# A change to a kernel

A Trainium2 kernel in raw Bass. Each change is traced through the code before it is run; then its result is given, and at the end why.

## The inputs

From the reference program:

~~~python
D_MODEL = 1024
BATCH = 1
SEQ = 1024
DEPTH = 1
CHUNK = 64
HEAD_DIM = 64
A_HEADS = 8
A_KV_HEADS = 2
A_GROUP = A_HEADS // A_KV_HEADS
WINDOW = 128
WINDOW_CHUNKS = WINDOW // CHUNK
BAND = WINDOW_CHUNKS * CHUNK
B_HEADS = 4
B_V_DIM = 2 * HEAD_DIM
Q_BLOCK = 128
A_Q = A_HEADS * HEAD_DIM
A_KV = A_KV_HEADS * HEAD_DIM
B_QK = B_HEADS * 2 * HEAD_DIM
B_V = B_HEADS * B_V_DIM
D_MIX = A_Q + B_V
D_IN = A_Q + 2 * A_KV + 2 * B_QK + B_V
SPLITS = [A_Q, A_Q + A_KV, A_Q + 2 * A_KV, A_Q + 2 * A_KV + B_QK, A_Q + 2 * A_KV + 2 * B_QK]
N_BUCKETS = 32
MAX_DISTANCE = 128
D_FF = 2816
CONV_WIDTH = 3
D_PLE = 256
NEG_INF = -1e30
EPS = 1e-6
kernel_name = 'hybrid_swa_sink_diffattn_convffn_block'
_drawn_inputs = setup_inputs
def setup_inputs(seed: int = 0) -> dict:
    key = jax.random.key(seed)
    ks = jax.random.split(key, 20)
    f32 = jnp.float32
    nrm = lambda k, shp, sc: jax.random.normal(k, shp, f32) * sc
    return {
        'x': nrm(ks[0], (BATCH, SEQ, D_MODEL), 1.0),
        'p': nrm(ks[1], (DEPTH, BATCH, SEQ, D_PLE), 1.0),
        'w_in': nrm(ks[2], (DEPTH, D_MODEL, D_IN), D_MODEL ** -0.5),
        'w_out': nrm(ks[3], (DEPTH, D_MIX, D_MODEL), D_MIX ** -0.5),
        'sinks': nrm(ks[4], (DEPTH, A_HEADS), 0.5),
        'lambda_q': nrm(ks[5], (DEPTH, 2, HEAD_DIM), 0.1),
        'lambda_k': nrm(ks[6], (DEPTH, 2, HEAD_DIM), 0.1),
        'subln_gain': 1.0 + nrm(ks[7], (DEPTH, B_V_DIM), 0.02),
        'rel_bias': nrm(ks[8], (N_BUCKETS, A_HEADS + B_HEADS), 0.5),
        'norm_mix': 1.0 + nrm(ks[9], (DEPTH, D_MODEL), 0.02),
        'norm_ffn': 1.0 + nrm(ks[10], (DEPTH, D_MODEL), 0.02),
        'norm_ple': 1.0 + nrm(ks[11], (DEPTH, D_MODEL), 0.02),
        'w_ffn_in': nrm(ks[12], (DEPTH, D_MODEL, 2 * D_FF), D_MODEL ** -0.5),
        'conv_w': nrm(ks[13], (DEPTH, CONV_WIDTH, D_FF), CONV_WIDTH ** -0.5),
        'conv_b': nrm(ks[14], (DEPTH, D_FF), 0.01),
        'w_ffn_out': nrm(ks[15], (DEPTH, D_FF, D_MODEL), D_FF ** -0.5),
        'w_ple': nrm(ks[16], (DEPTH, D_PLE, D_MODEL), D_PLE ** -0.5),
        'w_ple_gate': nrm(ks[17], (DEPTH, D_MODEL, D_MODEL), D_MODEL ** -0.5),
        'norm_final': 1.0 + nrm(ks[18], (D_MODEL,), 0.02),
    }
def setup_inputs(seed=0):
    import zlib
    import numpy as np
    out = dict(_drawn_inputs(seed))
    spreads = {}
    factors = {'sinks': 64.0,
     'subln_gain': 5.159,
     'norm_mix': 2.819,
     'norm_ffn': 4.352,
     'norm_ple': 64.0,
     'conv_b': 25.338,
     'norm_final': 8.444}
    for name, (base, spread) in spreads.items():
        noise = np.random.default_rng([zlib.crc32(name.encode()), seed]).standard_normal(out[name].shape)
        drawn = base * np.exp(spread * noise) if base else spread * noise
        out[name] = __import__('jax').numpy.asarray(drawn.astype(out[name].dtype))
    for name, factor in factors.items():
        out[name] = (out[name] * factor).astype(out[name].dtype)
    return out
~~~

## The kernel

This version passes the check below. Parts that the changes do not touch are left out, as marked.

~~~python
import math
from contextlib import ExitStack
import numpy as np
import concourse.bass as bass
from concourse import mybir
F32 = mybir.dt.float32
F32R = mybir.dt.float32r
ALU = mybir.AluOpType
ACT = mybir.ActivationFunctionType
AX = mybir.AxisListType
P = 128
D = 1024
SEQ = 1024
KD = D // P
NT = SEQ // P
# ... lines 16 to 29 left out
HALF = 512
# ... lines 31 to 48 left out
def build(nc, x, p, w_in, w_out, sinks, lambda_q, lambda_k, subln_gain, rel_bias, norm_mix, norm_ffn,
# ... lines 50 to 61 left out
    first = ExitStack()
    act_t = sb(first, "act_t", [P, 2, KD, SEQ], F32R)
    first.close()
    act_f = sb(ctx, "act_f", [P, 2 * KD * SEQ])
    ident = sb(ctx, "ident", [P, P])
# ... lines 67 to 72 left out
    ps = ctx.enter_context(nc.psum_tensor("ps", [P, 8, HALF], F32))
# ... lines 74 to 115 left out
    xs = sb(late, "xs", [P, 2, D])
    g_ffn = sb(late, "g_ffn", [P, D])
    conv = sb(late, "conv", [P, D])
    gel = sb(late, "gel", [P, D])
    more = sb(late, "more", [P, 2 * D + HALF], F32R)
    a_buf = sb(late, "a_buf", [P, D + 8])
# ... lines 122 to 124 left out
    hx = sb(other, "hx", [P, NT, D], F32R)
# ... lines 126 to 131 left out
    def wo(k, part):
        if k < 2:
            return act_t[:, part, 2 + k, :]
        at = {4: (0, 1), 5: (2, 3), 6: (4, 5), 2: (11, 12), 3: (13, 14), 7: (10, 15)}[k][part] * D
        return wbuf[:, at:at + D]
    HALF_X = slice(0, HALF), slice(HALF, SEQ)
    t4x = wbuf[:, 6 * D:10 * D].rearrange("p (j n) -> p j n", j=4)
# ... lines 139 to 147 left out
    def w_there(eng, f, gate):
        s = 2 * (f % 2) + gate
        eng.wait_ge(raw_loaded[s] if s < 3 else S.gffn_in, (48, 48, 32, 16)[s] + 16 * (f // 2 + 1))
    def blk_there(eng, q, n):
        eng.wait_ge(wv_loaded[q], (16 if q < 5 else 0) + 16 * n)
    def s_tmp(n, f):
        if f == 0 and n <= 2:
            return gel[:, HALF_X[n - 1]]
        return xs[:, (n - 1) // 2, HALF_X[(n - 1) % 2]]
    def u_buf(f):
        return wbuf_f[:, (10 + f % 2) * D:(11 + f % 2) * D]
    def su_buf(n):
# ... lines 160 to 166 stand in the diff
    NPROD = len(order)
    nth = {o: i for i, o in enumerate(order)}
    NQ = NF // 2
    NSTEP = 7 * NQ
    NFILL = NPROD + 2 * NSTEP
# ... lines 172 to 178 left out
    misc = [conv[:, 0:HALF], conv[:, HALF:D], gel[:, 0:HALF], gel[:, HALF:D], a_buf[:, 0:HALF]]
# ... lines 180 to 184 left out
    B_RES = (1, 3, 4, 1, 5, 2, 3)
# ... lines 186 to 192 left out
    def wp_raw(k):
        return wbuf_f[:, (6 + KP + k) * D:(7 + KP + k) * D]
    def banks(r):
        return group_bank[r % 2]
# ... lines 197 to 206 stand in the diff
    g_ple, g_fin = g_ffn, raw[:, 2, :]
    p_in = xs[:, 1, :].rearrange("p (s n) -> p s n", s=2)
    u_ops = nc.dram_tensor("u_ops", (7, NQ, P, HALF), F32).ap()
    h_mem = nc.dram_tensor("h_mem", (NT, P, D), F32).ap()
    names = """a_stored ident_ready cols_in cols_t onehot_in brow_t brow_ready brow_out bias_in consts_in
    consts_ready consts_scaled gain_in sq0 ms0 pow0 xs0_ready tr0 xhi0 xlo0 wv_hi wv_lo vproj vhi vlo vshift
    w_loaded w_hi w_lo unit_done unit_hi unit_lo
    a_scores a_logits a_exp a_probs a_turned a_thi a_tlo a_pv a_ohi a_olo
    b_scores b_max b_exp b_diff b_turned b_thi b_tlo b_pv b_part b_sum b_sq b_y b_yturned b_yhi b_ylo
    wo_hi wo_lo mix_c mix_45 mix_23 c_done c_added oproj h_mid sq1 ms1 pow1 xs1_ready tr1 xhi1 xlo1 gffn_in o_row
    t_tok t3_tok op_hi op_lo prod s1 s2 s3 s4 p1_out u2 u4 tap0 c11 c12 c21 c22 conv_done gelu_done
    u_ready su u_st pad_zero t_low h_fin wp_in wg_hi wg_lo gple_in gfin_in sq2 ms2 pow2 xs2_ready tr2 xhi2 xlo2 gate_done pp_done
    sig_done gated h_new sq3 ms3 pow3 o_ready o_stored dve_self act_self pool_self""".split()
    for n in names:
        sem(n)
    S = type("S", (), sems)
    def ring(name, n):
        return [ctx.enter_context(nc.semaphore(f"{name}{k}")) for k in range(n)]
# ... lines 225 to 251 left out
        at = 5 * HALF + P * ((n - 1) % NT + 1 if n <= NBS else 0) + P * (m - turned_with(n)[0])
# ... lines 253 to 257 left out
        first = sum(2 if m % NT < 4 else 1 for m in range(C_FROM, min(n, NBS))) + (n - NBS if n > NBS else 0)
# ... lines 259 to 264 left out
    O_ROWS = (4, 5, 6, 7, 2, 3)
    WO_ORDER = (0, 1) + O_ROWS
    WO_SPLITS = {20: (0,), 21: (1,), 25: (2,), 26: (3,), NBS + 1: (4,), NBS + 2: (5,), NBS + 3: (6,), NBS + 4: (7,)}
    def mix_dst(m, part):
# ... lines 269 to 271 left out
        return act_t[:, part, 4 + hh, i * P:(i + 1) * P]
# ... lines 273 to 276 left out
    def tile_dst(j, half, part):
        sl = slice(HALF * half, HALF * (half + 1))
        if j == 0:
            return k_a[:, part, sl]
# ... lines 281 to 283 left out
        return qk[:, st % 2, u, part, sl]
    def unit_src(u):
        src = ps[:, unit_bank(u), :]
        return src.rearrange("p (c q) -> p c q", q=CHUNK) if 1 <= u // 2 <= 4 else src
# ... lines 288 to 300 left out
        at = (n // NT * HD * 8 + l) * SEQ + n % NT * P
        return bass.AP(mix_a.tensor, mix_a.offset + at, [[8 * SEQ, HD], [2 * SEQ, 4], [1, P]])
    def mix_a_in(st, ge):
        at = (st * HD * 8 + 2 * ge) * SEQ
# ... lines 305 to 307 left out
    def _(sp):
# ... lines 309 to 379 left out
        def mix_a_back(kt, done):
            for e in range(2):
                sp.dma_start(bits(act_t[HD * e:HD * e + HD, :, kt, :]), mix_a_in(kt % 2, 2 * (kt // 2) + e)).then_inc(done, 16)
# ... lines 383 to 388 left out
        def load_wo(j):
            k = WO_ORDER[j]
            if j >= 3:
                sp.wait_ge(S.wo_lo, j - 2)
# ... lines 393 to 418 left out
        sp.wait_ge(S.c_done, 2 * NT)
# ... lines 420 to 422 left out
        sp.dma_start(g_ffn[:, :], row(norm_ffn, D)).then_inc(S.gffn_in, 16)
# ... lines 424 to 429 left out
        def load_g(f):
            if f >= 2:
                sp.wait_ge(S.s1, f - 1)
                sp.wait_ge(S.op_lo, nth[4, f - 2] + 1)
            sp.dma_start(w_tile(f, 1).rearrange("p (k n) -> p k n", k=KD), w_fi[:, :, DFF + f * P:DFF + (f + 1) * P]
                         ).then_inc(S.gffn_in if f % 2 else raw_loaded[1], 16)
# ... lines 436 to 454 left out
        sp.wait_ge(S.wo_lo, KD)
# ... lines 456 to 458 left out
        for i in range(NT):
            sp.wait_ge(S.h_mid, i + 1)
            sp.dma_start(h_mem[O_TILE[i]], h[:, O_TILE[i], :]).then_inc(x_again[O_TILE[i]], 16)
        sp.wait_ge(S.xs1_ready, NT)
# ... lines 463 to 468 left out
        def load_u(s):
            r, q = s // NQ, s % NQ
            if s >= 4:
                sp.wait_ge(S.op_lo, NPROD + 2 * (s - 4) + 1)
# ... lines 473 to 484 left out
        sp.wait_ge(S.op_lo, nth[4, NF - 2] + 1)
# ... lines 486 to 502 left out
        for s in range(8, NSTEP):
# ... lines 504 to 530 left out
            if s >= 5 * NQ + 4 and s < 5 * NQ + 4 + KD:
                r = s - 5 * NQ - 4
                if r == 0:
                    sp.wait_ge(S.op_lo, NPROD + 2 * 5 * NQ)
                    sp.wait_ge(S.t_low, 4 * NQ)
                sp.dma_start(wg_raw(r), w_ple_gate[r * P:(r + 1) * P, :]).then_inc(wv_loaded[r], 16)
        sp.wait_ge(S.op_lo, NPROD + 2 * (6 * NQ + 8))
# ... lines 538 to 558 left out
    def _(pool):
        nc.gpsimd.memset(ident[:, :], 0.0).then_inc(S.pool_self, 1)
        nc.gpsimd.memset(stat[:, 63:64], -0.5).then_inc(S.pool_self, 1)
        pool.wait_ge(S.pool_self, 2)
        nc.gpsimd.affine_select(out=ident[:, :], in_=ident[:, :], compare_op=ALU.not_equal, fill=1.0, base=0,
                                pattern=[[-1, P]], channel_multiplier=1).then_inc(S.ident_ready, 1)
        def power(src, dst, ready, done, n):
            pool.wait_ge(ready, n + 1)
            nc.gpsimd.tensor_tensor(dst, src, stat[:, 63:64], ALU.pow).then_inc(done, 1)
# ... lines 568 to 570 left out
        def link(ins):
            chain[0] += 1
            ins.then_inc(S.pool_self, 1)
            pool.wait_ge(S.pool_self, chain[0])
        for n in range(NBS):
# ... lines 576 to 581 left out
            link(nc.gpsimd.tensor_scalar(stat[:, st + 1:st + 2], stat[:, st:st + 1], 1.0 / P, EPS, ALU.mult, ALU.add))
            link(nc.gpsimd.tensor_tensor(stat[:, st + 2:st + 3], stat[:, st + 1:st + 2], stat[:, 63:64], ALU.pow))
            if n == 0:
                pool.wait_ge(S.consts_scaled, 1)
            link(nc.gpsimd.tensor_scalar(o, o, stat[:, st + 2:st + 3], None, ALU.mult))
# ... lines 587 to 589 left out
        def minus(dst, a, b, done):
            nc.gpsimd.tensor_tensor(dst, a, b, ALU.subtract).then_inc(done, 1)
        def plus(dst, a, b, done):
            nc.gpsimd.tensor_tensor(dst, a, b, ALU.add).then_inc(done, 1)
        def s1(f):
            w_there(pool, f, 1)
            if f == 0:
# ... lines 597 to 603 stand in the diff
        def s3(f):
# ... lines 605 to 622 stand in the diff
        s1(1)
        s3(1)
        s1(2)
        s3(2)
        def su(f):
# ... lines 628 to 630 left out
            if f % 2 == 0:
                if q >= 1:
                    pool.wait_ge(S.u_st, 112 * q)
                minus(su_buf(3), a0[:, 0:HALF], a0[:, HALF:SEQ], S.su)
# ... lines 635 to 641 left out
            minus(su_buf(2), su_buf(1), a0[:, 0:HALF], S.su)
# ... lines 643 to 645 left out
            minus(su_buf(4), a1[:, 0:HALF], su_buf(2), S.su)
# ... lines 647 to 659 left out
    def _(act):
        def copy(dst, src, done, scale=1.0):
            nc.scalar.activation(dst, src, ACT.Copy, scale=scale).then_inc(done, 1)
        def square(src, junk, acc, done):
            nc.scalar.activation(junk, src, ACT.Square, accum_out=acc).then_inc(done, 1)
        def split_v(r):
            act.wait_ge(wv_loaded[r], 16)
            copy(wv[:, 0, :, P * r:P * r + P], raws[r], S.wv_hi)
        def split_w(j):
# ... lines 669 to 673 left out
            copy(w_sl[:, j % 2, 0], w_raw[:, :, :], S.w_hi)
        def x_hi0(t):
            act.wait_ge(S.tr0, t + 1)
            b = 2 * (t % 2)
            copy(act_t[:, 0, :, t * P:(t + 1) * P], ps[:, b:b + 2, :].rearrange("p b (k n) -> p (b k) n", k=4), S.xhi0)
        for t in range(NT + 2):
# ... lines 680 to 695 left out
            if t >= 2:
# ... lines 697 to 701 left out
                copy(v_a[:, u, 0, :], ps[:, 6 + u % 2, P:2 * P], S.vhi)
            if t == 2:
                act.wait_ge(S.cols_t, 1)
                copy(cols[:, :], ps[:, 7, 0:4 * NF], S.act_self)
# ... lines 706 to 735 left out
        def wo_hi(x):
# ... lines 737 to 750 left out
        for n in range(NA + 3):
# ... lines 752 to 762 left out
            if n < NA:
                act.wait_ge(S.a_logits, n + 1)
                for j in range(4):
                    k0 = first_key(n, j % 2)
# ... lines 767 to 777 left out
        for n in range(NBS + 5):
            if 2 <= n <= NBS + 1:
                act.wait_ge(S.b_turned, n - 1)
            for m in turned_with(n - 1):
# ... lines 782 to 786 left out
                copy(mix_dst(m, 0), y_bank(n - 1, m), S.b_yhi)
            if 2 <= n <= NBS + 1:
# ... lines 789 to 795 left out
                copy(a_t[:, 0, 0:w], psf[:, 5 * HALF:5 * HALF + w], S.b_thi)
# ... lines 797 to 806 left out
            for x in WO_SPLITS.get(n, ()):
                wo_hi(x)
# ... lines 809 to 817 left out
        def op_hi(k):
            if k < 2:
                act.wait_ge(S.oproj, 1)
            elif k < 4:
                act.wait_ge(S.o_row, 1)
            elif k < RING:
                act.wait_ge(S.oproj, NT)
            else:
                act.wait_ge(S.prod, user(k - RING) + 1)
            if k < NPROD:
                n, f = order[k]
                if n in (1, 2):
                    w_there(act, f, 0)
                    src = w_half(f, 0, n - 1)
                elif n == 4:
                    w_there(act, f, 1)
                    src = w_half(f, 1, 1)
                elif n == 5:
                    act.wait_ge(S.s1, f + 1)
                    src = s_tmp(1, f)
                elif n == 6:
                    act.wait_ge(S.s2, f + 1)
                    src = s_tmp(2, f)
                elif n == 7:
                    act.wait_ge(S.s3, f + 1)
                    src = s_tmp(3, f)
                else:
                    act.wait_ge(S.s4, f + 1)
                    src = s_tmp(4, f)
            else:
                s = (k - NPROD) // 2
                r, q = s // NQ, s % NQ
                if k % 2 == NPROD % 2:
                    act.wait_ge(x_loaded[s % 4], (64 if s % 4 < 2 else 0) + 16 * (s // 4 + 1))
                    src = u_raw(s)
                else:
                    if r == 0:
                        blk_there(act, q, 1)
                    elif r == 1:
                        blk_there(act, q, 2)
                    elif r == 2:
                        blk_there(act, q, 4)
                    else:
                        act.wait_ge(S.t_low, {3: 2 * q + 2, 4: 2 * q + 1, 5: 2 * NQ + q + 1, 6: 3 * NQ + q + 1}[r])
# ... lines 862 to 896 stand in the diff
        def pos(n, f):
            act.wait_ge(S.prod, nth[n, f] + 1)
        def fill(n, f):
            for k in fills_after(nth[n, f]):
                op_hi(k)
        def p1_out(f):
# ... lines 903 to 906 left out
            copy(p1_buf, ps[:, bank_of[1], :], S.p1_out)
        def tap0(f):
            act.wait_ge(S.c12, f + 1)
            nc.scalar.activation(conv[:, :], a_buf[:, 0:SEQ], ACT.Identity, scale=cols[:, f:f + 1],
                                 bias=cols[:, f + 3 * NF:f + 3 * NF + 1]).then_inc(S.tap0, 1)
        def gelu(f):
            act.wait_ge(S.conv_done, f + 1)
            if f >= 1:
                act.wait_ge(S.u_ready, f)
# ... lines 916 to 925 stand in the diff
        for n, f in order[0:4]:
            fill(n, f)
        fill(6, 0)
        p1_out(1)
# ... lines 930 to 952 left out
        def wg_split(r):
# ... lines 954 to 956 left out
            copy(act_t[:, 0, r, :], wg_raw(r), S.wg_hi)
        def wp_split(k):
            act.wait_ge(S.wp_in, 16 * KP)
            act.wait_ge(S.prod, NPROD + NSTEP)
            copy(wp[:, 0, k, :], wp_raw(k), S.wg_hi)
        def ple_norm(t):
# ... lines 963 to 965 left out
            square(h[:, t, :], xs[:, 0, :], stat[:, 56 + t % 2:57 + t % 2], S.sq2)
        def ple_hi(t):
# ... lines 968 to 972 left out
            copy(pt[:, t % 2, 0, :], ps[:, 5 if t < 2 else 2, 0:DPLE], S.xhi2)
# ... lines 974 to 992 left out
        for t in range(NT):
# ... lines 994 to 997 left out
            if t >= 1:
                act.wait_ge(S.h_new, t)
                square(h[:, t - 1, :], conv[:, :], stat[:, 58 + t % 2:59 + t % 2], S.sq3)
                act.wait_ge(S.sq3, t)
            if t < last:
                act.wait_ge(S.gate_done, t + 1)
                nc.scalar.activation(conv[:, :], ps[:, 3:5, :].rearrange("p b n -> p (b n)"), ACT.Sigmoid
                                     ).then_inc(S.sig_done, 1)
        for half in range(2):
            act.wait_ge(S.gate_done, last + half + 1)
            nc.scalar.activation(conv[:, HALF_X[half]], ps[:, 3 + half, :], ACT.Sigmoid).then_inc(S.sig_done, 1)
# ... lines 1009 to 1012 left out
    def _(dve):
        self_n = [0]
        def link(ins):
            self_n[0] += 1
            ins.then_inc(S.dve_self, 1)
            dve.wait_ge(S.dve_self, self_n[0])
        def low(dst, src, hi, done, scale=None):
            if scale is None:
                ins = nc.vector.tensor_tensor(dst, src, hi.bitcast(F32), ALU.subtract)
            else:
                ins = nc.vector.scalar_tensor_tensor(out=dst, in0=src, scalar=scale, in1=hi.bitcast(F32),
                                                     op0=ALU.mult, op1=ALU.subtract)
            if done is not None:
                ins.then_inc(done, 1)
            return ins
        def mean_eps(src, dst, width, done):
            nc.vector.tensor_scalar(dst, src, 1.0 / width, EPS, ALU.mult, ALU.add).then_inc(done, 1)
        def split_v(r):
            dve.wait_ge(S.wv_hi, r + 1)
            dst = wv[:, :, :, P * r:P * r + P]
# ... lines 1033 to 1036 left out
        def x_lo0(t):
            dve.wait_ge(S.xhi0, t + 1)
            b = 2 * (t % 2)
            sl = slice(t * P, (t + 1) * P)
# ... lines 1041 to 1138 left out
        def wo_low(x):
            dve.wait_ge(S.wo_hi, x + 1)
            low(wo(WO_ORDER[x], 1), raw[:, x % 3, :], wo(WO_ORDER[x], 0), S.wo_lo)
        def c_add(c):
            sl = slice(HALF * (c % 2), HALF * (c % 2 + 1))
            dve.wait_ge(x_again[c // 2], 16)
            dve.wait_ge(S.c_done, c + 1)
            nc.vector.tensor_tensor(h[:, c // 2, sl], ps[:, c_bank(c), :], h[:, c // 2, sl], ALU.add).then_inc(S.c_added, 1)
# ... lines 1147 to 1150 left out
        for n in range(NA + 3):
            if n < NA:
# ... lines 1153 to 1157 left out
                for j in range(4):
                    g, c = j // 2, j % 2
                    k0 = first_key(n, c)
                    ins = nc.vector.tensor_tensor_reduce(
                        out=e_a(n)[:, P * j + k0:P * (j + 1)],
                        in0=ps[:, 1 + 2 * (n % 2) + g, P * c + k0:P * (c + 1)],
                        in1=bias_a[:, s, g, k0:P], scale=1.0, scalar=LOWEST, op0=ALU.add, op1=ALU.max,
                        accum_out=small[:, o + j:o + j + 1])
                    if k0:
                        nc.vector.memset(e_a(n)[:, P * j:P * j + k0], 0.0)
                link(ins)
                sink = [sinkt[:, 4 * x + 2 * s:4 * x + 2 * s + 2].unsqueeze(2).to_broadcast([P, 2, 2]) for x in range(2)]
                mx, neg, dif = (small[:, o + 4 * x:o + 4 * x + 4].rearrange("p (g c) -> p g c", g=2) for x in range(3))
                link(nc.vector.scalar_tensor_tensor(out=neg, in0=mx, scalar=-1.0, in1=sink[1], op0=ALU.mult,
                                                    op1=ALU.min))
                nc.vector.tensor_tensor(dif, neg, sink[0], ALU.add).then_inc(S.a_logits, 1)
            if n >= 3:
                m = n - 3
                dve.wait_ge(S.a_ohi, m + 1)
                low(mst_a[0:HD, 1, :], ps[0:HD, 6 + m % 2, :], mst_a[0:HD, 0, :], S.a_olo)
            if 2 <= n <= NA + 1:
                m = n - 2
                dve.wait_ge(S.a_thi, m + 1)
                low(a_t[:, 1, 0:HALF], ps[:, 5, :], a_t[:, 0, 0:HALF], S.a_tlo)
            if 1 <= n <= NA:
# ... lines 1183 to 1185 left out
                link(nc.vector.tensor_tensor(small[:, o + 20:o + 24], small[:, o + 12:o + 16], small[:, o + 16:o + 20],
                                             ALU.add))
                link(nc.vector.reciprocal(small[:, o + 24:o + 28], small[:, o + 20:o + 24]))
# ... lines 1189 to 1201 left out
        for n in range(NBS + 5):
            if 2 <= n <= NBS:
                b_diffs(n - 1)
            if 2 <= n <= NBS + 1:
# ... lines 1206 to 1208 left out
                low(a_t[:, 1, 0:w], psf[:, 5 * HALF:5 * HALF + w], a_t[:, 0, 0:w], S.b_tlo)
            for m in turned_with(n - 1):
                dve.wait_ge(S.b_yhi, turned_with(n - 1)[-1] + 1)
                low(mix_dst(m, 1), y_bank(n - 1, m), mix_dst(m, 0), S.b_ylo)
# ... lines 1213 to 1222 left out
        def minus(dst, a, b):
            return nc.vector.tensor_tensor(dst, a, b, ALU.subtract)
        def s2(f):
            dve.wait_ge(S.s1, f + 1)
            w_there(dve, f, 0)
            minus(s_tmp(2, f), s_tmp(1, f), w_half(f, 0, 0)).then_inc(S.s2, 1)
# ... lines 1229 to 1235 stand in the diff
            if k < NPROD:
                n, f = order[k]
                if n == 6:
                    s2(f)
                    if f >= 1:
                        s4(f)
                if (n, f) == (7, 0):
                    s4(0)
                src = (w_half(f, 0, n - 1) if n in (1, 2) else w_half(f, 1, 1) if n == 4
                       else s_tmp({5: 1, 6: 2, 7: 3, 3: 4}[n], f))
            else:
                s = (k - NPROD) // 2
                src = u_raw(s) if k % 2 == NPROD % 2 else res[B_RES[s // NQ]][s % NQ]
# ... lines 1249 to 1265 stand in the diff
            t, j, b = O_TILE[i], i // 2, 2 * (i % 2)
# ... lines 1267 to 1296 stand in the diff
            dve.wait_ge(S.prod, nth[n, f] + 1)
        def fill(n, f):
            for k in fills_after(nth[n, f]):
                op_lo(k)
        def c11(f):
# ... lines 1302 to 1305 left out
            nc.vector.tensor_tensor(a_buf[:, 2:2 + HALF], ps[:, bank_of[2], :], p1_buf, ALU.add).then_inc(S.c11, 1)
# ... lines 1307 to 1310 left out
        def u3(f):
# ... lines 1312 to 1315 left out
            link(nc.vector.tensor_tensor(u3_buf, ps[:, bank_of[7], :], u2_buf, ALU.add))
        def u4_c22(f):
# ... lines 1318 to 1324 left out
            nc.vector.tensor_tensor(u_buf(f)[:, HALF:SEQ], ps[:, bank_of[5], :], u3_buf, ALU.add).then_inc(S.c22, 1)
        def c21(f):
# ... lines 1327 to 1334 left out
            nc.vector.tensor_tensor(u_buf(f)[:, 0:HALF], ps[:, bank_of[4], :], u3_buf, ALU.add).then_inc(S.c21, 1)
        def c12(f):
# ... lines 1337 to 1340 left out
            nc.vector.tensor_tensor(a_buf[:, 2 + HALF:2 + SEQ], ps[:, bank_of[3], :], u2_buf, ALU.add).then_inc(S.c12, 1)
        def taps(f):
# ... lines 1343 to 1345 left out
            link(nc.vector.scalar_tensor_tensor(out=conv[:, :], in0=a_buf[:, 1:1 + SEQ], scalar=tap(1), in1=conv[:, :],
                                                op0=ALU.mult, op1=ALU.add))
            nc.vector.scalar_tensor_tensor(out=conv[:, :], in0=a_buf[:, 2:2 + SEQ], scalar=tap(2), in1=conv[:, :],
                                           op0=ALU.mult, op1=ALU.add).then_inc(S.conv_done, 1)
        def gated(f):
            dve.wait_ge(S.gelu_done, f + 1)
            dve.wait_ge(S.c21, f + 1)
# ... lines 1353 to 1362 stand in the diff
        for n, f in order[0:4]:
            fill(n, f)
        u2(0)
        fill(6, 0)
# ... lines 1367 to 1412 left out
        def ple_norm(t):
# ... lines 1414 to 1418 left out
            nc.vector.scalar_tensor_tensor(out=xs[:, 0, :], in0=h[:, t, :], scalar=stat[:, 28 + t:29 + t],
                                           in1=g_ple[:, :], op0=ALU.mult, op1=ALU.mult).then_inc(S.xs2_ready, 1)
        def ple_lo(t):
            dve.wait_ge(S.xhi2, t + 1)
            b = 3 if t < 2 else 0
            low(ut[:, t % 2, 1, :], ps[:, b:b + 2, :].rearrange("p b n -> p (b n)"), ut[:, t % 2, 0, :], None)
            low(pt[:, t % 2, 1, :], ps[:, 5 if t < 2 else 2, 0:DPLE], pt[:, t % 2, 0, :], S.xlo2)
        def w_sum(dst, a, b, n):
            minus(dst, a, b).then_inc(S.t_low, 1)
# ... lines 1428 to 1471 left out
        for t in range(NT):
            if t >= 1:
# ... lines 1474 to 1479 left out
                nc.vector.tensor_tensor(h[:, m, :], conv[:, :], h[:, m, :], ALU.add).then_inc(S.h_new, 1)
# ... lines 1481 to 1494 left out
        for half in range(2):
            sl = HALF_X[half]
            dve.wait_ge(S.sig_done, m + half + 1)
            nc.vector.tensor_tensor(conv[:, sl], ps[:, 5 + half, :], conv[:, sl], ALU.mult).then_inc(S.gated, 1)
            dve.wait_ge(S.gated, m + half + 1)
            nc.vector.tensor_tensor(h[:, m, sl], conv[:, sl], h[:, m, sl], ALU.add).then_inc(S.h_new, 1)
# ... lines 1501 to 1505 left out
        for half in range(2):
            sl = HALF_X[half]
            nc.vector.scalar_tensor_tensor(out=gel[:, sl], in0=h[:, m, sl], scalar=stat[:, 44 + m:45 + m],
                                           in1=g_fin[:, sl], op0=ALU.mult, op1=ALU.mult).then_inc(S.o_ready, 1)
    @block.tensor
    def _(pe):
# ... lines 1512 to 1514 left out
        def turn8(src, bank, done):
            for k in range(KD):
                ins = nc.tensor.transpose(psf[:, bank * HALF + k * P:bank * HALF + (k + 1) * P],
                                          src[:, k * P:(k + 1) * P], ident[:, :])
            ins.then_inc(done, 1)
# ... lines 1520 to 1547 left out
        nc.tensor.transpose(ps[:, 7, 0:4 * NF], prow[0:4 * NF, :], ident[0:4 * NF, 0:4 * NF]).then_inc(S.cols_t, 1)
# ... lines 1549 to 1579 left out
        def c_unit(c):
            t, half = c // 2, c % 2
            if c == 0:
                pe.wait_ge(S.wo_lo, C_ROWS)
                pe.wait_ge(S.mix_c, 16 * 2 * C_ROWS)
                pe.wait_ge(S.unit_lo, NUNIT)
            else:
                if c in c_units(NBS + 1):
                    pe.wait_ge(S.b_exp, 2 * NBS)
                pe.wait_ge(S.c_added, c - 1 if c_bank(c - 1) != c_bank(c) else c)
# ... lines 1590 to 1593 left out
            ins.then_inc(S.c_done, 1)
# ... lines 1595 to 1600 left out
        def b_score(n):
# ... lines 1602 to 1609 left out
            if n == NBS - 4:
                pe.wait_ge(S.c_added, c_units(n)[0])
# ... lines 1612 to 1621 left out
        for n in range(NA + 3):
            if n < NA:
# ... lines 1624 to 1628 left out
                for c in range(2):
                    ch = 2 * t + c
                    k0 = first_key(n, c)
# ... lines 1632 to 1638 left out
            if n >= 3:
# ... lines 1640 to 1645 left out
                for g in range(2):
                    for c in range(2):
# ... lines 1648 to 1652 left out
                        for z, (a, b) in enumerate(SPLIT3):
# ... lines 1654 to 1656 left out
            if 2 <= n <= NA + 1:
# ... lines 1658 to 1661 left out
                for j in range(4):
                    ins = nc.tensor.transpose(ps[:, 5, P * j:P * (j + 1)], e_a(m)[:, P * j:P * (j + 1)],
                                              ident[:, :])
# ... lines 1665 to 1669 left out
        def y_turn(n):
            for y in turned_with(n - 1):
                pe.wait_ge(S.b_ylo, y + 1)
            for y in turned_with(n):
                pe.wait_ge(S.b_y, y + 1)
                nc.tensor.transpose(y_bank(n, y), y_t[y % 2], ident[:, :]).then_inc(S.b_yturned, 1)
        for n in range(NBS + 2):
# ... lines 1677 to 1685 left out
            if 1 <= n <= NBS:
# ... lines 1687 to 1689 left out
                for k in range(nk):
                    ins = nc.tensor.transpose(psf[:, 5 * HALF + k * P:5 * HALF + (k + 1) * P],
                                              e_t[:, m % 2, 0, k * P:(k + 1) * P], ident[:, :])
# ... lines 1693 to 1705 left out
        def oproj(i, rows, last_use=False):
            t = O_TILE[i]
            for k in rows:
                if i <= 1:
                    pe.wait_ge(S.wo_lo, WO_ORDER.index(k) + 1)
                    if k == 2:
                        pe.wait_ge(S.mix_23, 16 * 4)
                for n, (a, b) in enumerate(SPLIT3):
                    for half in range(2):
                        ins = mm(ps[:, 2 * (i % 2) + half, :], act_t[:, a, k, t * P:(t + 1) * P],
                                 wo(k, b)[:, HALF * half:HALF * (half + 1)],
                                 k == O_ROWS[0] and n == 0, k == O_ROWS[-1] and n == 2)
            if rows[-1] == O_ROWS[-1]:
                ins.then_inc(S.oproj, 1)
            if last_use:
                ins.then_inc(S.o_row, 1)
        for c in c_units(NBS + 2):
            c_unit(c)
        pe.wait_ge(S.mix_45, 16 * 4)
        pe.wait_ge(S.b_exp, 2 * NBS)
        oproj(1, O_ROWS[:2])
        y_turn(NBS + 2)
        pe.wait_ge(S.c_added, 2 * NT)
        oproj(0, O_ROWS[:2])
        y_turn(NBS + 3)
        pe.wait_ge(S.b_ylo, 3 * NT)
        oproj(0, O_ROWS[2:3])
        oproj(1, O_ROWS[2:3])
        pe.wait_ge(S.b_ylo, NBS)
        oproj(0, O_ROWS[3:4])
# ... lines 1736 to 1762 stand in the diff
            oproj(i, O_ROWS[:1], i == NT - 1)
# ... lines 1764 to 1781 stand in the diff
        x_t1 = [[act_t[:, b, k, HALF:SEQ] for k in range(4)] for b in range(2)]
        x_t2 = [[hx[:, 0:4, HALF * b + k * P:HALF * b + (k + 1) * P] for k in range(4)] for b in range(2)]
        x_t3 = [[hx[:, 4:8, HALF * b + k * P:HALF * b + (k + 1) * P] for k in range(4)] for b in range(2)]
        x_t4 = [[t4x[:, :, HALF * b + k * P:HALF * b + (k + 1) * P] for k in range(4)] for b in range(2)]
        def product(n, f, x):
            i = nth[n, f]
            pe.wait_ge(S.op_lo, i + 1)
            dst = ps[:, bank_of[n], :]
            if n in (4, 6, 7):
                dst = dst.rearrange("p (j n) -> p j n", j=4)
            for k in range(4):
                for z, (a, b) in enumerate(SPLIT3):
                    ins = mm(dst, op(i)[:, a, k * P:(k + 1) * P], x[b][k], k == 0 and z == 0,
# ... lines 1795 to 1818 left out
                pe.wait_ge(S.c21, f)
            product(4, f, x_t4)
        def p3(f):
            if f >= 1:
# ... lines 1823 to 1840 stand in the diff
            p7(f)
            p5(f)
            p4(f)
            p3(f)
# ... lines 1845 to 1852 left out
        def step(r, q):
            s = NQ * r + q
            if q == 0:
# ... lines 1856 to 1859 left out
                elif r == 1:
# ... lines 1861 to 1863 left out
            pe.wait_ge(S.op_lo, NPROD + 2 * s + 2)
            u, w = op(NPROD + 2 * s), op(NPROD + 2 * s + 1)
            for j in range(4):
                for z, (a, b) in enumerate(SPLIT3):
# ... lines 1868 to 1870 left out
        def ple_turn(t):
# ... lines 1872 to 1875 left out
            for k in range(KP):
                nc.tensor.transpose(ps[:, 5 if t < 2 else 2, k * P:(k + 1) * P], p_in[:, t % 2, k * P:(k + 1) * P],
                                    ident[:, :])
            turn8(xs[:, 0, :], 3 if t < 2 else 0, S.tr2)
# ... lines 1880 to 1887 left out
        def gate(t, halves):
            for k in range(KD):
                if t == 0:
                    pe.wait_ge(S.wg_lo, k + 1)
                for n, (a, b) in enumerate(SPLIT3):
                    for half in halves:
                        ins = mm(ps[:, 3 + half, :], ut[:, t % 2, a, k * P:(k + 1) * P],
                                 act_t[:, b, k, HALF * half:HALF * (half + 1)],
                                 k == 0 and n == 0, k == KD - 1 and n == 2)
            ins.then_inc(S.gate_done, 1)
        def p_wp(t, halves):
            for k in range(KP):
                for n, (a, b) in enumerate(SPLIT3):
# ... lines 1901 to 1939 left out
        elif name not in ('rel_bias', 'norm_final'):
# ... lines 1941 to 1953 left out
~~~

## The check

Each version is built for the chip and then run in the instruction-level simulator with its race detector on. The run must end, and the outputs must be finite and agree with the reference within bounds. A version can fail by a data race, a semaphore race, a deadlock, NaN or inf, wrong values, a read of memory that it has not written, or a refusal by the build. The simulator fills memory that was never written with NaN and refuses most reads of bytes that still belong to an earlier tile.

## Change 1, to the kernel above

~~~diff
--- before.py
+++ after.py
@@ -160,7 +160,7 @@
         return wbuf_f[:, 12 * D + HALF * (n - 1):12 * D + HALF * n]
     p1_buf, u2_buf = wbuf_f[:, 14 * D:14 * D + HALF], wbuf_f[:, 14 * D + HALF:15 * D]
     u3_buf = more_f[:, 2 * D:2 * D + HALF]
-    t_tmp = {1: conv[:, 0:HALF], 2: conv[:, HALF:D], 3: u3_buf, 4: a_buf[:, HALF + 4:D + 4]}
+    t_tmp = {1: u3_buf, 2: conv[:, 0:HALF], 3: conv[:, HALF:D], 4: a_buf[:, HALF + 4:D + 4]}
     bank_of = {1: 0, 2: 1, 6: 2, 7: 3, 5: 4, 4: 5, 3: 6}
     order = [(1, 0), (2, 0), (1, 1), (2, 1)] + [(n, f) for f in range(2) for n in (6, 7, 5, 4, 3)]
     order += [(n, f) for f in range(2, NF) for n in (1, 2, 6, 7, 5, 4, 3)]
@@ -197,10 +197,10 @@
     def u_raw(s):
         return raw[:, s % 4 // 2, HALF_X[s % 2]]
     O_TILE = (0, 4, 1, 5, 2, 6, 3, 7)
-    turn_no = {(1, 0): 1, (2, 0): 2, (3, 0): 3, (1, 1): 4, (4, 0): 5, (2, 1): 6, (3, 1): 7, (1, 2): 8, (4, 1): 9,
-               (2, 2): 10, (3, 2): 11, (1, 3): 12, (4, 2): 13, (2, 3): 14, (3, 3): 15, (4, 3): 16}
-    def turn_bank(g, j):
-        return 4 if turn_no[g, j] % 2 else 6
+    turn_no = {(g, j): 2 * j + g for g in (1, 2) for j in range(4)}
+    split_order = [(1, 0)] + [x for j in (1, 2, 3) for x in ((2, j - 1), (5, j - 1), (3, j - 1), (1, j), (4, j - 1))]
+    split_order += [(3, 3), (5, 3), (4, 3), (2, 3)]
+    split_no = {x: n + 1 for n, x in enumerate(split_order)}
     ut = wbuf[:, 10 * D:14 * D].rearrange("p (s l n) -> p s l n", s=2, l=2)
     pt = wbuf[:, 14 * D:15 * D].rearrange("p (s l n) -> p s l n", s=2, l=2)
     wp = wbuf[:, 6 * D:10 * D].rearrange("p (l k n) -> p l k n", l=2, k=KP)
@@ -597,7 +597,6 @@
                 pool.wait_ge(S.oproj, 1)
             if f == 1:
                 pool.wait_ge(S.tr1, turn_no[2, 3])
-                pool.wait_ge(S.t_tok, 4)
             if f >= 2:
                 pool.wait_ge(S.op_lo, nth[5, f - 1] + 1)
             plus(s_tmp(1, f), w_half(f, 1, 0), w_half(f, 1, 1), S.s1)
@@ -605,18 +604,11 @@
             w_there(pool, f, 0)
             if f == 0:
                 pool.wait_ge(S.tr1, turn_no[2, 3])
-                pool.wait_ge(S.t_tok, 4)
-                pool.wait_ge(S.t3_tok, 4)
             else:
                 pool.wait_ge(S.op_lo, nth[7, f - 1] + 1)
             minus(s_tmp(3, f), w_half(f, 0, 0), w_half(f, 1, 0), S.s3)
         for i in range(NT):
             power(stat[:, i:i + 1], stat[:, 8 + i:9 + i], S.ms1, S.pow1, i)
-            if i % 2 == 1:
-                pool.wait_ge(S.xs1_ready, i + 1)
-                if i >= 3:
-                    pool.wait_ge(S.tr1, turn_no[3, i // 2 - 1])
-                minus(t_tmp[3], xs[:, 1, HALF:D], xs[:, 1, 0:HALF], S.t3_tok)
             if i == 4:
                 s1(0)
         s3(0)
@@ -862,35 +854,37 @@
                     src = res[B_RES[r]][q]
             copy(op(k)[:, 0, :], src, S.op_hi)
         def x_hi(g, j):
-            act.wait_ge(S.tr1, turn_no[g, j])
-            b = turn_bank(g, j)
-            src = ps[:, b:b + 2, :]
-            if g <= 2:
-                t = j + 4 * (g - 1)
-                copy(act_t[:, 0, :, t * P:(t + 1) * P], src.rearrange("p b (k n) -> p (b k) n", k=4), S.xhi1)
+            if g == 1:
+                act.wait_ge(S.tr1, turn_no[1, j])
+                copy(act_t[:, 0, :, j * P:(j + 1) * P], ps[:, 4:6, :].rearrange("p b (k n) -> p (b k) n", k=4), S.xhi1)
+            elif g == 2:
+                act.wait_ge(S.tr1, turn_no[2, j])
+                copy(act_t[:, 0, 4:8, (j + 4) * P:(j + 5) * P], ps[:, 7, :].rearrange("p (k n) -> p k n", k=4), S.xhi1)
+            elif g == 5:
+                act.wait_ge(S.t3_tok, j + 1)
+                copy(act_t[:, 0, 0:4, (j + 4) * P:(j + 5) * P], t_tmp[1].rearrange("p (k n) -> p k n", k=4), S.xhi1)
             elif g == 3:
+                act.wait_ge(S.t3_tok, j + 1)
                 act.wait_ge(x_again[j], 32)
                 act.wait_ge(x_again[j + 4], 32)
-                copy(hx[:, :, 0:HALF].rearrange("p (u j) n -> p u j n", u=2)[:, :, j, :], src, S.xhi1)
+                copy(hx[:, :, 0:HALF].rearrange("p (u j) n -> p u j n", u=2)[:, :, j, :],
+                     conv[:, :].rearrange("p (u n) -> p u n", u=2), S.xhi1)
             else:
-                copy(t4x[:, j, 0:HALF], ps[:, b, :], S.xhi1)
+                act.wait_ge(S.t_tok, j + 1)
+                copy(t4x[:, j, 0:HALF], t_tmp[4], S.xhi1)
         for i in range(NT):
             j = i // 2
             if i == 2:
                 x_hi(1, 0)
             if i >= 3 and i % 2 == 1:
-                x_hi(2, j - 1)
-                x_hi(3, j - 1)
                 if i == NT - 1:
                     op_hi(2)
                     op_hi(3)
-                x_hi(1, j)
-                x_hi(4, j - 1)
+                for g, pair in ((2, j - 1), (5, j - 1), (3, j - 1), (1, j), (4, j - 1)):
+                    x_hi(g, pair)
             act.wait_ge(S.h_mid, i + 1)
             if i >= 2:
                 act.wait_ge(S.tr1, turn_no[1 + i % 2, j - 1])
-                act.wait_ge(S.t_tok, j)
-                act.wait_ge(S.t3_tok, j)
             square(h[:, O_TILE[i], :], xs[:, i % 2, :], stat[:, 56 + i % 2:57 + i % 2], S.sq1)
             if i in (4, 6):
                 op_hi(i // 2 - 2)
@@ -916,10 +910,11 @@
             nc.scalar.activation(gel[:, :], conv[:, :], ACT.Gelu).then_inc(S.gelu_done, 1)
         p1_out(0)
         op_hi(4)
-        x_hi(2, 3)
         x_hi(3, 3)
+        x_hi(5, 3)
         op_hi(5)
         x_hi(4, 3)
+        x_hi(2, 3)
         op_hi(6)
         op_hi(7)
         op_hi(8)
@@ -1229,7 +1224,6 @@
         def s4(f):
             if f == 0:
                 dve.wait_ge(S.tr1, turn_no[2, 3])
-                dve.wait_ge(S.t3_tok, 4)
             dve.wait_ge(S.s2, f + 1)
             minus(s_tmp(4, f), w_half(f, 0, 1), s_tmp(2, f)).then_inc(S.s4, 1)
         def op_lo(k):
@@ -1249,17 +1243,28 @@
             dve.wait_ge(S.op_hi, k + 1)
             low(op(k)[:, 1, :], src, op(k)[:, 0, :], S.op_lo)
         def x_lo(g, j):
-            dve.wait_ge(S.xhi1, turn_no[g, j])
-            b = turn_bank(g, j)
-            src = ps[:, b:b + 2, :]
-            if g <= 2:
-                sl = slice((j + 4 * (g - 1)) * P, (j + 4 * (g - 1) + 1) * P)
-                low(act_t[:, 1, :, sl], src.rearrange("p b (k n) -> p (b k) n", k=4), act_t[:, 0, :, sl], S.xlo1)
+            dve.wait_ge(S.xhi1, split_no[g, j])
+            if g == 1:
+                sl = slice(j * P, (j + 1) * P)
+                low(act_t[:, 1, :, sl], ps[:, 4:6, :].rearrange("p b (k n) -> p (b k) n", k=4), act_t[:, 0, :, sl], S.xlo1)
+            elif g in (2, 5):
+                sl, k0 = slice((j + 4) * P, (j + 5) * P), 4 if g == 2 else 0
+                src = ps[:, 7, :] if g == 2 else t_tmp[1]
+                low(act_t[:, 1, k0:k0 + 4, sl], src.rearrange("p (k n) -> p k n", k=4), act_t[:, 0, k0:k0 + 4, sl], S.xlo1)
             elif g == 3:
                 dst = hx[:, :, :].rearrange("p (u j) n -> p u j n", u=2)[:, :, j, :]
-                low(dst[:, :, HALF:D], src, dst[:, :, 0:HALF], S.xlo1)
+                low(dst[:, :, HALF:D], conv[:, :].rearrange("p (u n) -> p u n", u=2), dst[:, :, 0:HALF], S.xlo1)
             else:
-                low(t4x[:, j, HALF:D], ps[:, b, :], t4x[:, j, 0:HALF], S.xlo1)
+                low(t4x[:, j, HALF:D], t_tmp[4], t4x[:, j, 0:HALF], S.xlo1)
+        def sums_12(j):
+            dve.wait_ge(S.tr1, turn_no[2, j])
+            if j >= 1:
+                dve.wait_ge(S.xlo1, split_no[4, j - 1])
+            link(minus(t_tmp[1], ps[:, 6, :], ps[:, 4, :]))
+            link(minus(t_tmp[2], ps[:, 7, :], t_tmp[1]))
+        def sums_34(j):
+            minus(t_tmp[3], ps[:, 7, :], ps[:, 6, :]).then_inc(S.t3_tok, 1)
+            minus(t_tmp[4], ps[:, 5, :], t_tmp[2]).then_inc(S.t_tok, 1)
         dve.wait_ge(S.gffn_in, 16)
         nc.vector.memset(a_buf[:, 0:2], 0.0).then_inc(S.pad_zero, 1)
         for i in range(NT):
@@ -1267,30 +1272,25 @@
             if i == 2:
                 x_lo(1, 0)
             if i >= 3 and i % 2 == 1:
-                x_lo(2, j - 1)
-                x_lo(3, j - 1)
-                if i == NT - 1:
-                    op_lo(2)
-                    op_lo(3)
-                x_lo(1, j)
-                x_lo(4, j - 1)
+                for g, pair in ((2, j - 1), (5, j - 1), (3, j - 1), (1, j)):
+                    x_lo(g, pair)
             dve.wait_ge(S.oproj, i + 1)
             nc.vector.tensor_tensor(h[:, t, :], ps[:, b:b + 2, :].rearrange("p b n -> p (b n)"), h[:, t, :],
                                     ALU.add).then_inc(S.h_mid, 1)
+            if i >= 2 and i % 2 == 0:
+                sums_12(j - 1)
+            if i >= 3 and i % 2 == 1:
+                x_lo(4, j - 1)
             dve.wait_ge(S.sq1, i + 1)
             mean_eps(stat[:, 56 + i % 2:57 + i % 2], stat[:, i:i + 1], D, S.ms1)
+            if i >= 2 and i % 2 == 0:
+                sums_34(j - 1)
+            if i == NT - 1:
+                op_lo(2)
+                op_lo(3)
             dve.wait_ge(S.pow1, i + 1)
             nc.vector.scalar_tensor_tensor(out=xs[:, i % 2, :], in0=h[:, t, :], scalar=stat[:, 8 + i:9 + i],
                                            in1=g_ffn[:, :], op0=ALU.mult, op1=ALU.mult).then_inc(S.xs1_ready, 1)
-            if i % 2 == 1:
-                dve.wait_ge(S.xs1_ready, i + 1)
-                if j >= 1:
-                    dve.wait_ge(S.tr1, turn_no[3, j - 1])
-                link(minus(t_tmp[1], xs[:, 1, 0:HALF], xs[:, 0, 0:HALF]))
-                link(minus(t_tmp[2], xs[:, 1, HALF:D], t_tmp[1]))
-                if j >= 1:
-                    dve.wait_ge(S.tr1, turn_no[4, j - 1])
-                minus(t_tmp[4], xs[:, 0, HALF:D], t_tmp[2]).then_inc(S.t_tok, 1)
             if i in (4, 6):
                 op_lo(i // 2 - 2)
         def pos(n, f):
@@ -1353,10 +1353,13 @@
             nc.vector.tensor_tensor(u_buf(f), u_buf(f), gel[:, :], ALU.mult).then_inc(S.u_ready, 1)
         op_lo(4)
         c11(0)
-        x_lo(2, 3)
+        sums_12(3)
+        sums_34(3)
         x_lo(3, 3)
+        x_lo(5, 3)
         op_lo(5)
         x_lo(4, 3)
+        x_lo(2, 3)
         op_lo(6)
         op_lo(7)
         op_lo(8)
@@ -1736,27 +1739,12 @@
         oproj(1, O_ROWS[3:4])
         oproj(0, O_ROWS[4:])
         oproj(1, O_ROWS[4:])
-        def turn4(src, bank):
-            for k in range(4):
-                ins = nc.tensor.transpose(ps[:, bank, k * P:(k + 1) * P], src[:, k * P:(k + 1) * P], ident[:, :])
-            return ins
         def x_turn(g, j):
-            n, b = turn_no[g, j], turn_bank(g, j)
-            if n >= 3:
-                pe.wait_ge(S.xlo1, n - 2)
-            if g == 1:
-                pe.wait_ge(S.xs1_ready, 2 * j + 1)
-                turn8(xs[:, 0, :], b, S.tr1)
-            elif g == 2:
-                pe.wait_ge(S.t_tok, j + 1)
-                turn4(t_tmp[1], b)
-                turn4(xs[:, 1, HALF:D], b + 1).then_inc(S.tr1, 1)
-            elif g == 3:
-                pe.wait_ge(S.t3_tok, j + 1)
-                turn4(t_tmp[2], b)
-                turn4(t_tmp[3], b + 1).then_inc(S.tr1, 1)
-            else:
-                turn4(t_tmp[4], b).then_inc(S.tr1, 1)
+            pe.wait_ge(S.xs1_ready, 2 * j + g)
+            if j >= 1:
+                pe.wait_ge(S.t_tok, j)
+                pe.wait_ge(S.xlo1, split_no[g, j - 1])
+            turn8(xs[:, g - 1, :], 2 + 2 * g, S.tr1)
         for i in range(2, NT):
             j = i // 2
             pe.wait_ge(S.h_mid, i - 1)
@@ -1764,18 +1752,17 @@
             if i == 2:
                 oproj(i, O_ROWS[1:3])
                 x_turn(1, 0)
-                oproj(i, O_ROWS[3:])
+                oproj(i, O_ROWS[3:5])
+                x_turn(2, 0)
+                oproj(i, O_ROWS[5:])
             elif i % 2 == 1:
+                oproj(i, O_ROWS[1:4])
+                x_turn(1, j)
+                oproj(i, O_ROWS[4:])
+            else:
+                oproj(i, O_ROWS[1:5])
                 x_turn(2, j - 1)
-                oproj(i, O_ROWS[1:2])
-                x_turn(3, j - 1)
-                oproj(i, O_ROWS[2:4])
-                x_turn(1, j)
-                oproj(i, O_ROWS[4:5])
-                x_turn(4, j - 1)
                 oproj(i, O_ROWS[5:])
-            else:
-                oproj(i, O_ROWS[1:])
         x_b11 = [[act_t[:, b, k, 0:HALF] for k in range(4)] for b in range(2)]
         x_b21 = [[act_t[:, b, 4 + k, 0:HALF] for k in range(4)] for b in range(2)]
         x_b22 = [[act_t[:, b, 4 + k, HALF:SEQ] for k in range(4)] for b in range(2)]
@@ -1823,18 +1810,16 @@
                 pe.wait_ge(S.c12, f)
             product(3, f, x_b22)
         pe.wait_ge(S.h_mid, NT - 1)
-        pe.wait_ge(S.xlo1, turn_no[1, 3])
+        pe.wait_ge(S.xlo1, split_no[1, 3])
         p1(0)
         p2(0)
+        x_turn(2, 3)
         p1(1)
-        x_turn(2, 3)
-        x_turn(3, 3)
         p2(1)
-        x_turn(4, 3)
         pe.wait_ge(S.h_mid, NT)
-        pe.wait_ge(S.xlo1, turn_no[3, 3])
+        pe.wait_ge(S.xlo1, split_no[3, 3])
         p6(0)
-        pe.wait_ge(S.xlo1, turn_no[4, 3])
+        pe.wait_ge(S.xlo1, split_no[2, 3])
         for f in range(2):
             if f == 1:
                 p6(1)
~~~

### Trace

1. The diff, in order.
- `t_tmp`: slot 1 moves to `u3_buf`, slots 2 and 3 to the halves of `conv`, slot 4 stays in `a_buf`.
- `turn_no` shrinks to 8 turns. `turn_bank` goes. `split_order`/`split_no` number 20 splits.
- Pool: the `t3_tok` subtraction and several waits go.
- ACT `x_hi`: group 5 is new; groups 5, 3 and 4 read `t_tmp` in SBUF, groups 1 and 2 read banks 4-5 and 7. The `t_tok`/`t3_tok` waits before `square` go.
- ACT tail: the order becomes (3,3), (5,3), (4,3), (2,3).
- DVE `s4`: one wait goes. `x_lo` follows `x_hi`. `sums_12` and `sums_34` are new and read banks 4-7.
- DVE loop and tail are reordered around the sums.
- PE: `turn4` goes, and `x_turn` makes eight-block turns into banks `2 + 2 * g`. The product waits are renumbered.

2. Do the counters match? Every xhi1 and xlo1 wait uses `split_no`. `split_order` gives (1,0)=1, (2,0)=2, (5,0)=3, (3,0)=4, (1,1)=5, (4,0)=6. For j=3, (2,2)=12, (5,2)=13, (3,2)=14, (1,3)=15, (4,2)=16, then (3,3)=17, (5,3)=18, (4,3)=19, (2,3)=20. ACT issues them in that order, and DVE does too: `x_lo(4, j - 1)` sits later in the iteration but still follows (1,j). PE issues turns (1,0), (2,0), (1,1), (2,1), ..., (2,3), so tr1 equals `2 * j + g`. The counts agree.

3. Can the waits form a cycle? At i=2 PE turns (1,0) with xs1_ready>=1, then (2,0) with xs1_ready>=2, both from DVE iterations 0 and 1. DVE at i=2 waits oproj>=3, which follows both turns, and `sums_12(0)` waits tr1>=2, already met. At i=3 turn (1,1) needs xs1_ready>=3, t_tok>=1 and xlo1>=1; DVE gives all in iteration 2. DVE at i=3 waits for split (1,1), which ACT makes after tr1>=3, and ACT reaches it before `h_mid` 4. At i=7, `x_turn(1, 3)` needs t_tok>=3, from `sums_34(2)` at i=6. In the tail `x_turn(2, 3)` needs xs1_ready 8, t_tok 3 and xlo1>=12, then `sums_12(3)` needs tr1>=8 and xlo1>=16. PE's `p6(0)` waits for 17 and the loop after it for 20. No cycle appears in the printed lines.

4. Are the SBUF temporaries safe? `sums_12(j)` waits xlo1 at `split_no[4, j - 1]`; that is behind splits (5), (3) and (1), so ACT and DVE have finished with all four slots. `x_hi(5, j)` waits t3_tok, which follows the linked write of slot 1. In the tail slot 4 covers `a_buf` columns 516 to 1027, while `c11(0)` writes 2 to 513. `xs` is reused by `square` only after tr1 shows its turn: i=2 waits tr1>=1, i=3 waits tr1>=2. With the sums no longer reading `xs`, the removed token waits are not needed there. `s1(1)`, `s3(0)` and `s4(0)` overwrite `xs` after tr1>=8, when both slots have been turned. These close.

5. Are the PSUM overwrites covered? Bank 6 is read only by sums, 4 and 5 by split (1) and sums, 7 by split (2) and sums. `x_turn` waits `t_tok` for the sums of j-1 and `split_no[g, j - 1]` for the split. PE writes are therefore ordered against the readers.

6. What of two readers of one bank? `sums_12` reads `ps[:, 7, :]` in its second line, and `sums_34` opens with `minus(t_tmp[3], ps[:, 7, :], ps[:, 6, :])`. ACT's `x_hi(2, j)` reads `ps[:, 7, :]` after only `act.wait_ge(S.tr1, turn_no[2, j])`. First trip:
- At i=2 DVE increments h_mid to 3, runs `sums_12(0)`, then waits sq1>=3.
- ACT at i=2 waits h_mid>=3 and tr1>=1 and issues `square`, raising sq1 to 3. The `op_hi` line applies only at i 4 and 6.
- ACT goes on to i=3, where `x_hi(2, 0)` asks tr1>=2. DVE's own `sums_12` needed the same 2, so that wait is met from the time the turn ended. ACT starts its 512-column read of bank 7, all 128 partitions.
- DVE, released by the same sq1, runs the tiny `mean_eps` and then `sums_34(0)`, a 512-column read of bank 7.
Nothing orders these two: the `t3_tok` wait first occurs in `x_hi(5, 0)`, after `x_hi(2, 0)`. The Trainium skill's page on PSUM says that ScalarE and VectorE on one bank and quadrant at once collide even when both only read, with wrong data for the readers. So this is an open bank conflict, and the shared release makes the overlap nearly sure.

7. Does it recur? At i=4, `sums_12(1)` and `sums_34(1)` meet ACT's `x_hi(2, 1)` at i=5 in the same way; ACT's `op_hi(0)` after `square` may delay it. The i=6/7 pair is similar. In the tail `x_hi(2, 3)` comes after `x_hi(4, 3)`, whose t_tok>=4 wait follows `sums_34(3)`; that one closes. Groups 1: `x_hi(1, j)` follows the turn that waited t_tok j, and `sums_12(j)` follows `x_lo(1, j)`; that closes too.

8. Are the new operands legal? `link(minus(t_tmp[1], ps[:, 6, :], ps[:, 4, :]))` gives a VectorE `tensor_tensor` two PSUM tensors, and `minus(t_tmp[3], ps[:, 7, :], ps[:, 6, :])` does as well. The same page of the Trainium skill says a VectorE instruction may take at most one PSUM tensor input, and that trn2 reads the second as zeros without an error. Then slot 1 would hold the turned bank 6 alone instead of the difference, and the factors t1, t2, t3 and t4 would all be off. The old code subtracted in SBUF before turning. Whether the build refuses this or the simulator follows it is not said, so refusal or wrong values both stay possible.

9. Weighing: counters, token order and temporary lifetimes hold. Two faults remain open: unordered ACT and DVE reads of bank 7 from the first trip onward, and two-PSUM subtractions. The bank conflict would be met during the run, before outputs are compared, and its missing wait is plain from the printed lines. The two-PSUM operand would appear as a refusal or as wrong values, if it is enforced at all. The expected failure is the bank conflict, with real doubt whether the detector counts a pair of reads.

Verdict before the run: it fails with a data race (chance of passing: 30 in 100).

### Result

The version was refused by the build.

~~~text
AssertionError: tensor_tensor: in0 and in1 cannot both be in PSUM; an instruction reads at most one non-scalar input from PSUM (copy one to SBUF first)
  line 1007, in build: @block.vector
  line 1281, in _: sums_12(j - 1)
  line 1263, in sums_12: link(minus(t_tmp[1], ps[:, 6, :], ps[:, 4, :]))
  line 1219, in minus: return nc.vector.tensor_tensor(dst, a, b, ALU.subtract)
~~~

## Trying a fix

Step 8 found this: the message names line 1263, `sums_12`, with banks 6 and 4 both in PSUM; `sums_34` repeats it with banks 7 and 6. Staging shared bank 6 in idle `t_tmp[3]` mends both. Step 6's bank 7 overlap gets `t_tok` before `x_hi(2, j)`.

~~~diff
--- before.py
+++ after.py
@@ -860,4 +860,5 @@
             elif g == 2:
                 act.wait_ge(S.tr1, turn_no[2, j])
+                act.wait_ge(S.t_tok, j + 1)
                 copy(act_t[:, 0, 4:8, (j + 4) * P:(j + 5) * P], ps[:, 7, :].rearrange("p (k n) -> p k n", k=4), S.xhi1)
             elif g == 5:
@@ -1261,8 +1262,9 @@
             if j >= 1:
                 dve.wait_ge(S.xlo1, split_no[4, j - 1])
-            link(minus(t_tmp[1], ps[:, 6, :], ps[:, 4, :]))
+            link(nc.vector.tensor_copy(t_tmp[3], ps[:, 6, :]))
+            link(minus(t_tmp[1], t_tmp[3], ps[:, 4, :]))
             link(minus(t_tmp[2], ps[:, 7, :], t_tmp[1]))
         def sums_34(j):
-            minus(t_tmp[3], ps[:, 7, :], ps[:, 6, :]).then_inc(S.t3_tok, 1)
+            minus(t_tmp[3], ps[:, 7, :], t_tmp[3]).then_inc(S.t3_tok, 1)
             minus(t_tmp[4], ps[:, 5, :], t_tmp[2]).then_inc(S.t_tok, 1)
         dve.wait_ge(S.gffn_in, 16)
~~~

Each subtraction now has one PSUM input. The old readers of slot 3 finish before the copy, through `split_no[4, j - 1]`; `link` orders the copy before its use, and the final subtraction is elementwise in place. The added `t_tok` wait follows a square that ACT has already issued, so it closes no visible cycle. The remaining risk is a lifetime or wait in left-out lines that the early refusal hid. A pass is likely. Chance of passing: 80 in 100.

The patched version passed the check.

The run confirms that the patched version builds and agrees with the reference in the simulator; it was not run on a chip. The patch cures the fault: both subtractions keep their place behind the turns, at the price of one extra VectorE copy per pair. The `t_tok` wait gives up the overlap of `x_hi(2, j)` with the sums of its pair. No run tested that hunk alone, so its need is not proven.

## Why change 1 failed

The deciding rule is that a VectorE instruction reads at most one tensor input from PSUM. The message states it, and the PSUM page of the Trainium skill has the same limit.

Before the change these subtractions read `xs` in SBUF, ahead of the turns, so the rule was not touched. The change moved them behind the turns, where their operands lie in banks 4 to 7. The sums for slots 2 and 4 pair one bank with an SBUF temporary and are legal.

On a chip. The build refuses this version, so no program exists and nothing reaches a chip.

The trace in hindsight. Step 8 found the line and the limit, then left it with "Whether the build refuses this or the simulator follows it is not said", and step 9 ranked it below the bank conflict. It assumed that a run would come first. An operand rule visible in the instruction itself, with both inputs sliced from `ps`, can be tested while the program is built, ahead of any schedule; it also holds on every schedule.

The conflict in step 6 was never run in the failing version. Its reasoning holds on the printed lines: `x_hi(2, j)` waited only on tr1 while `sums_34` read bank 7. In the patched version the `t_tok` wait puts that copy after the sums of its pair. The pass does not show whether the check would have reported the overlap without the wait.

Step 8's "t1, t2, t3 and t4 would all be off" holds if a second PSUM input reads as zeros; no run shows it.

To carry over. When a change gives a VectorE instruction operands in PSUM, count its tensor inputs there, leaving out per-partition scalar operands. Two of them are a fault on every schedule, and for `tensor_tensor` the build refuses them, so rank that ahead of any fault that needs a run.
